# A change to a kernel

A Trainium2 kernel in raw Bass for eight cores. Each change is traced through the code before it is run; then its result is given, and at the end why.

## The inputs

From the reference program:

~~~python
D_MODEL = 1024
BATCH = 8
SEQ = 2048
DEPTH = 4
DEC_BATCH = 128
DEC_SEQ = 1
PAST_LEN = 16384
PAGE_SIZE = 128
N_META = 16
D_CONV = D_MODEL
CONV_A_WIDTH = 3
CONV_A_GROUPS = 16
D_RNN = D_MODEL
RG_HEADS = 16
RG_HEAD_DIM = D_RNN // RG_HEADS
CONV_B_WIDTH = 4
RG_C = 8.0
D_FF = 2816
FFN_CONV_WIDTH = 3
EPS = 1e-6
D_IN = 3 * D_CONV + 2 * D_RNN + 2 * D_MODEL
kernel_name = "hybrid_shortconv_rglru_convffn_meta_step"
def setup_inputs(seed: int = 0) -> dict:
    key = jax.random.key(seed)
    ks = jax.random.split(key, 40)
    f32 = jnp.float32
    nrm = lambda k, shape, s: jax.random.normal(k, shape, f32) * s
    u = jax.random.uniform(ks[30], (DEPTH, D_RNN), f32, 0.9, 0.999)
    s = u ** (1.0 / RG_C)
    rg_lambda = jnp.log(s) - jnp.log1p(-s)
    return {
        "x_prompt": nrm(ks[0], (BATCH, SEQ, D_MODEL), 1.0),
        "x_sample": nrm(ks[1], (DEC_BATCH, DEC_SEQ, D_MODEL), 1.0),
        "state_conv_a": nrm(ks[2], (DEPTH, DEC_BATCH, CONV_A_WIDTH - 1, D_CONV), 1.0),
        "state_conv_b": nrm(ks[3], (DEPTH, DEC_BATCH, CONV_B_WIDTH - 1, D_RNN), 1.0),
        "state_rglru": nrm(ks[4], (DEPTH, DEC_BATCH, D_RNN), 0.5),
        "state_conv_ffn": nrm(ks[5], (DEPTH, DEC_BATCH, FFN_CONV_WIDTH - 1, D_FF), 1.0),
        "meta_tokens": nrm(ks[6], (N_META, D_MODEL), 1.0),
        "norm_mix": 1.0 + nrm(ks[7], (DEPTH, D_MODEL), 0.02),
        "norm_ffn": 1.0 + nrm(ks[8], (DEPTH, D_MODEL), 0.02),
        "norm_final": 1.0 + nrm(ks[9], (D_MODEL,), 0.02),
        "w_in": nrm(ks[10], (DEPTH, D_MODEL, D_IN), D_MODEL ** -0.5),
        "b_gate": nrm(ks[11], (DEPTH, 2 * D_MODEL), 0.02),
        "conv_a_w": nrm(ks[12], (DEPTH, CONV_A_WIDTH, D_CONV), CONV_A_WIDTH ** -0.5),
        "w_a_out": nrm(ks[13], (DEPTH, D_CONV, D_MODEL), D_CONV ** -0.5),
        "conv_b_w": nrm(ks[14], (DEPTH, CONV_B_WIDTH, D_RNN), CONV_B_WIDTH ** -0.5),
        "conv_b_b": nrm(ks[15], (DEPTH, D_RNN), 0.02),
        "rg_w_a": nrm(ks[16], (DEPTH, RG_HEADS, RG_HEAD_DIM, RG_HEAD_DIM), RG_HEAD_DIM ** -0.5),
        "rg_b_a": nrm(ks[17], (DEPTH, D_RNN), 0.02),
        "rg_w_x": nrm(ks[18], (DEPTH, RG_HEADS, RG_HEAD_DIM, RG_HEAD_DIM), RG_HEAD_DIM ** -0.5),
        "rg_b_x": nrm(ks[19], (DEPTH, D_RNN), 0.02),
        "rg_lambda": rg_lambda,
        "w_b_out": nrm(ks[20], (DEPTH, D_RNN, D_MODEL), D_RNN ** -0.5),
        "w_o": nrm(ks[21], (DEPTH, D_MODEL, D_MODEL), D_MODEL ** -0.5),
        "ffn_w_up": nrm(ks[22], (DEPTH, D_MODEL, D_FF), D_MODEL ** -0.5),
        "ffn_w_gate": nrm(ks[23], (DEPTH, D_MODEL, D_FF), D_MODEL ** -0.5),
        "ffn_conv_w": nrm(ks[24], (DEPTH, FFN_CONV_WIDTH, D_FF), FFN_CONV_WIDTH ** -0.5),
        "ffn_conv_b": nrm(ks[25], (DEPTH, D_FF), 0.02),
        "ffn_w_down": nrm(ks[26], (DEPTH, D_FF, D_MODEL), D_FF ** -0.5),
    }
~~~

## The kernel

This version passes the check below. Parts that the changes do not touch are left out, as marked.

~~~python
from contextlib import ExitStack
import numpy as np
import concourse.bass as bass
import concourse.mybir as mybir
from concourse.bass_utils import run_bass_kernel_spmd
F32 = mybir.dt.float32
BF16 = mybir.dt.bfloat16
AF = mybir.ActivationFunctionType
ALU = mybir.AluOpType
L = 4
D = 1024
DC = 8
DFF = 2816
FC = 22
DIN = 7168
NMETA = 16
SEQ = 2048
NS = 16
NTOK = NMETA + SEQ + NS
NG = 3
NU = L * NG
GT = 704
TILE = (352, 352, 336)
NPR = (704, 704, 656)
EPS = 1e-6
NV = 208
V_G1, V_G2, V_BG, V_CAW, V_CBW, V_CBB, V_RBA, V_RBX, V_LAM, V_FCW, V_FCB = (
    0, 8, 16, 32, 56, 88, 96, 104, 112, 120, 186)
def build_nc():
    nc = bass.Bass("TRN2", target_bir_lowering=False)
    def din(name, shape):
        return nc.dram_tensor(name, list(shape), F32, kind="ExternalInput").ap()
    def dout(name, shape):
        return nc.dram_tensor(name, list(shape), F32, kind="ExternalOutput").ap()
# ... lines 35 to 55 left out
    with ExitStack() as st:
        def sbt(name, shape, dt):
            return st.enter_context(nc.sbuf_tensor(name, list(shape), dt))
        def sem(name):
            return st.enter_context(nc.semaphore(name))
# ... lines 61 to 93 left out
        wm = sbt("wm", [128, 4 * 4096], BF16)
# ... lines 95 to 118 left out
        psa = st.enter_context(nc.psum_tensor("psa", [128, 8, 512], F32))
        UNITS = [(l, g) for l in range(L) for g in range(NG)]
        def nt_of(u):
            return TILE[u % NG]
        def wide(u):
            return 2 * TILE[u % NG]
        def bank(b, u):
            return psa[:, b, 0:nt_of(u)]
        def pair(p, u):
            return psa[:, 2 * p:2 * p + 2, 0:nt_of(u)]
        def two(ap):
            return ap.rearrange("p (t n) -> p t n", t=2)
        def xcols(u, c, t=None):
            g0 = (u % NG) * GT
            if t is None:
                return x_sb[:, c, g0:g0 + wide(u)]
            return x_sb[:, c, g0 + t * nt_of(u):g0 + (t + 1) * nt_of(u)]
        def tcols(u, t):
            return slice(t * nt_of(u), (t + 1) * nt_of(u))
# ... lines 138 to 143 left out
        d_R = [sem(f"d_R{j}") for j in range(4)]
        d_h = [sem("d_h0"), sem("d_h1")]
        d_sta, d_stb, d_sth, d_stf = (sem(n) for n in ("d_sta", "d_stb", "d_sth", "d_stf"))
        o_y, o_oa, o_ob, o_oh, o_of = (sem(n) for n in ("o_y", "o_oa", "o_ob", "o_oh", "o_of"))
        o_sha, o_shb, o_shf = (sem(n) for n in ("o_sha", "o_shb", "o_shf"))
        m_st, m_s2, m_g, m_x, m_C, m_h, m_B, m_r, m_i = (
            sem(n) for n in ("m_st", "m_s2", "m_g", "m_x", "m_C", "m_h", "m_B", "m_r", "m_i"))
        m_ma, m_mb, m_ya, m_yb, m_o, m_u, m_gt, m_dn = (
            sem(n) for n in ("m_ma", "m_mb", "m_ya", "m_yb", "m_o", "m_u", "m_gt", "m_dn"))
        a_pro, a_sq1, a_sq2, a_ln, a_rstd = (sem(n) for n in ("a_pro", "a_sq1", "a_sq2", "a_ln", "a_rstd"))
        a_G, a_xr, a_C, a_cb, a_ca, a_xcb, a_t, a_A, a_ti, a_M = (
            sem(n) for n in ("a_G", "a_xr", "a_C", "a_cb", "a_ca", "a_xcb", "a_t", "a_A", "a_ti", "a_M"))
        a_ga, a_gb, a_u, a_cf, a_si = (sem(n) for n in ("a_ga", "a_gb", "a_u", "a_cf", "a_si"))
        v_pro, v_c0, v_hn, v_ua, v_cb, v_ca, v_ya, v_M, v_B1, v_B2, v_H, v_yb = (
            sem(n) for n in ("v_pro", "v_c0", "v_hn", "v_ua", "v_cb", "v_ca", "v_ya", "v_M", "v_B1", "v_B2",
                             "v_H", "v_yb"))
        v_pa, v_pb, v_mix, v_xo, v_cf, v_zz, v_x6, v_ys, v_sum = (
            sem(n) for n in ("v_pa", "v_pb", "v_mix", "v_xo", "v_cf", "v_zz", "v_x6", "v_ys", "v_sum"))
        p_hb, p_ha, p_hf, p_sb, p_sa, p_sf, p_m1, p_y, p_ys, p_sh, p_hs, p_hist, p_ca, p_M, p_q = (
            sem(n) for n in ("p_hb", "p_ha", "p_hf", "p_sb", "p_sa", "p_sf", "p_m1", "p_y", "p_ys", "p_sh", "p_hs", "p_hist", "p_ca", "p_M", "p_q"))
        VPRO = 17
# ... lines 165 to 176 left out
        def whole_rank(u, kind):
            extra = sum(1 for w in range(NU - 1) if UNITS[w][0] == L - 1 and (w + 1 < u if kind == 1 else w < u))
            return (u if kind == 1 else u + 2) + extra
        def sq1_count(u, kind, j):
            return 4 * whole_rank(u, kind) + j + 1
        def sum_count(u, kind, j):
            return 9 * (whole_rank(u, kind) - 1) + (2 * j + 1 if j < 4 else 9)
        def last_taken(u, kind):
            return st_rank[(u, kind, 0)]
        def hn1_count(u):
            return 24 * u + 16
        def hn2_count(u, t):
            return 24 * u + 24 + 8 * t
        def steps(u, c, rows, per, extra=1):
            return per * (rows * u + c) + extra * (rows * (u // NG) + (c if u % NG == NG - 1 else 0))
        HIST = 13
        def hs_count(i):
            u, c = divmod(i, DC)
            return (u // NG) * 3 * DC + (3 * (c + 1) if u % NG == NG - 1 else 0)
        def squares2_rows(n):
            return [zz[:, FC - 2, 0:n], zz[:, FC - 1, 0:n], fine[:, 2, :].bitcast(BF16)[:, 0:n]]
        def squares2(u, o, t):
            return yab[:, (8 + o) * (GT // 2):(8 + o) * (GT // 2) + nt_of(u)]
        SEQ = (0, 1, 2, 3, 0, 1, 2, 3, 0, 1, 2, 3, 1, 2, 0, 1, 2, 0, 1, 2, 3)
        RP = [wm[:, 4096 * j:4096 * (j + 1)] for j in range(4)]
        SP = [wm[:, 8192 * j:8192 * j + 5120] for j in range(2)]
        HALF = [wm[:, 8192 * j + 5120:8192 * j + 5120 + FC * 128] for j in range(2)]
        def ring_value(u, k):
            return 16 * (SEQ.count(SEQ[k]) * u + SEQ[:k + 1].count(SEQ[k]))
        def w1_value(u, c):
            return 16 * (4 * u + c // 2 + 1)
        def last_down(o):
            value = 16 * (o // 4 + 1)
            j = (o % 4) // 2
            if o % 2 == 0:
                return HALF[j], d_h[j], 16 * 4 * (NU - 1) + value
            return SP[j][:, 0:FC * 128], d_S[j], 16 * 4 * NU + value
        with nc.Block() as block:
            @block.tensor
            def _(pe):
                def group(out, lhs, rhs, first=True, last=True):
                    ins = None
                    for k in range(len(lhs)):
                        ins = pe.matmul(out, lhs[k], rhs[k], start=(first and k == 0),
                                        stop=(last and k == len(lhs) - 1))
                    return ins
                def stats(b, u, t, sq):
                    group(bank(b, u), [ones_bf[:]] * DC, [sq[:, c, tcols(u, t)] for c in range(DC)]).then_inc(m_st, 1)
                def stats_of_halves(b, u, kind, t):
                    if t == 0:
                        pe.wait_ge(v_sum, sum_count(u, kind, 4))
                    group(bank(b, u), [ones_bf[:]] * 2, [halves[:, h, tcols(u, t)] for h in range(2)]).then_inc(m_st, 1)
                def both(p, u, W, src):
                    for t in range(2):
                        ins = group(bank(2 * p + t, u), [W(k) for k in range(DC)],
                                    [src[:, k, tcols(u, t)] for k in range(DC)])
                    return ins
                def down(u, o, p, place):
                    W6 = place.rearrange("p (kc j) -> p kc j", kc=FC)
                    for t in range(2):
                        ins = group(bank(2 * p + t, u), [W6[:, kk, :] for kk in range(FC)],
                                    [zz[:, kk, tcols(u, t)] for kk in range(FC)])
                    ins.then_inc(m_dn, 1)
                def mixers_front(u, c, W1):
                    i = DC * u + c
                    if u == 0:
                        pe.wait_ge(d_piece[c % 2], 16 * ((c + 1) // 2))
                    else:
                        pe.wait_ge(d_S[c % 2], w1_value(u, c))
                    if c == 0:
                        pe.wait_ge(v_hn, hn1_count(u))
                        pe.wait_ge(a_u, FC * u)
                        pe.wait_ge(a_ln, norm_rank[(u, 1, 1)] + 1)
                    else:
                        pe.wait_ge(v_ua, i)
                    both(0, u, W1(3), hn1).then_inc(m_x, 1)
                    if c == 0:
                        pe.wait_ge(v_zz, FC * u - 1 if u else 0)
                    else:
                        pe.wait_ge(a_t, i)
                    both(1, u, W1(4), hn1).then_inc(m_g, 1)
                    if u > 0:
                        pe.wait_ge(d_h[c % 2], 16 * (4 * (u - 1) + c // 2 + 1))
                        if c == 0:
                            pe.wait_ge(v_zz, FC * u)
                        else:
                            pe.wait_ge(a_ti, i)
                        down(u - 1, c, 2, HALF[c % 2])
                    if u == 0:
                        pe.wait_ge(d_S[c % 2], w1_value(0, c))
                        pe.wait_ge(a_xr, i + 1)
                        both(0, u, W1(2), hn1).then_inc(m_h, 1)
                    if c == 0:
                        pe.wait_ge(v_zz, FC * u)
                    else:
                        pe.wait_ge(v_ya, i)
                    both(3, u, W1(1), hn1).then_inc(m_C, 1)
                def heads(b, gate, u, c, t, swapped):
                    for h in range(2):
                        rows = slice(64 * h, 64 * h + 64)
                        to = 64 * (1 - h if swapped else h)
                        ins = pe.matmul(psa[to:to + 64, b, 0:nt_of(u)], rgw[rows, gate, c, rows], xcb[rows, tcols(u, t)],
                                        start=True, stop=True, tile_position=(64 * h, to))
                    return ins
                def idle(times):
                    for j in range(times):
                        pe.matmul(psa[:, 3, 0:128], ones_bf[:], ones_bf[:], start=True, stop=True)
                def first_chunk(W1):
                    def one(b, s, t, from_norm=False):
                        for k in range(DC):
                            if from_norm:
                                pe.wait_ge(v_hn, DC * t + k + 1)
                            ins = pe.matmul(bank(b, 0), W1(s)(k), hn1[:, k, tcols(0, t)], start=(k == 0), stop=(k == DC - 1))
                        return ins
                    idle(14)
                    pe.wait_ge(d_w0[0], 16)
                    pe.wait_ge(a_ln, 1)
                    for k in range(DC):
                        pe.wait_ge(v_hn, k + 1)
                        pe.matmul(bank(0, 0), W1(3)(k), hn1[:, k, tcols(0, 0)], start=(k == 0), stop=(k == DC - 1))
                        if k < DC - 1:
                            idle(2)
                    pe.wait_ge(a_sq1, 4)
                    stats(1, 0, 1, sq1)
                    pe.wait_ge(d_w0[1], 16)
                    one(2, 4, 0)
                    pe.wait_ge(d_w0[2], 16)
                    one(6, 1, 0)
                    one(4, 2, 0)
                    pe.wait_ge(a_ln, 2)
                    one(1, 3, 1, from_norm=True).then_inc(m_x, 1)
                    one(3, 4, 1).then_inc(m_g, 1)
                    one(7, 1, 1).then_inc(m_C, 1)
                    one(5, 2, 1).then_inc(m_h, 1)
                    pe.wait_ge(d_S[0], 16)
                    pe.wait_ge(a_C, 1)
                    both(3, 0, W1(0), hn1).then_inc(m_B, 1)
                def stage1(u):
                    l, g = UNITS[u]
                    for c in range(DC):
                        i = DC * u + c
                        v = SP[c % 2].rearrange("p (kc s j) -> p kc s j", kc=DC, s=5)
                        def W1(s):
                            return lambda k: v[:, k, s, :]
                        if u == 0 and c == 0:
                            first_chunk(W1)
                        else:
                            mixers_front(u, c, W1)
                        if u > 0:
                            pe.wait_ge(a_xr, i + 1)
                            both(0, u, W1(2), hn1).then_inc(m_h, 1)
                        if c == 0 and g == 0:
                            pe.wait_ge(d_rgw, 16 * (l + 1))
                        pe.wait_ge(a_xcb, i + 1)
                        pe.wait_ge(a_G, i + 1)
                        if u == 0:
                            for t in range(2):
                                ins = group(bank(2 + t, u), [rgw[:, 0, c, :]], [xcb[:, tcols(u, t)]])
                            ins.then_inc(m_r, 1)
                            if c > 0:
                                pe.wait_ge(a_ti, i)
                            else:
                                pe.wait_ge(v_ua, 1)
                            for t in range(2):
                                ins = group(bank(4 + t, u), [rgw[:, 1, c, :]], [xcb[:, tcols(u, t)]])
                            ins.then_inc(m_i, 1)
                        else:
                            pe.wait_ge(v_x6, DC * (u - 1) + c + 1)
                            for t in range(2):
                                r = heads(2 + t, 0, u, c, t, False)
                                ins = heads(4 + t, 1, u, c, t, True)
                            r.then_inc(m_r, 1)
                            ins.then_inc(m_i, 1)
                        if i > 0:
                            pe.wait_ge(a_C, i + 1)
                            both(3, u, W1(0), hn1).then_inc(m_B, 1)
                def stage2(u):
                    last_norm = u > 0 and UNITS[u - 1][0] == L - 1
                    def W2(m, s):
                        v = RP[SEQ[m]].rearrange("p (kc s j) -> p kc s j", kc=DC, s=4)
                        return lambda k: v[:, k, s, :]
                    def front(m):
                        i = DC * u + m
                        p = 0 if m == 0 else 2
                        pe.wait_ge(d_R[SEQ[m]], ring_value(u, m))
                        if m == 0:
                            pe.wait_ge(v_ua, DC * u + DC)
                        elif m == 1:
                            pe.wait_ge(a_ti, DC * u + DC)
                        else:
                            pe.wait_ge(a_ga, i)
                        both(p, u, W2(m, 2), hn1).then_inc(m_ma, 1)
                        if m == 0:
                            pe.wait_ge(a_t, DC * u + DC)
                        elif m == 1:
                            pe.wait_ge(v_ya, DC * u + DC)
                        else:
                            pe.wait_ge(a_gb, i)
                        both(p + 1, u, W2(m, 3), hn1).then_inc(m_mb, 1)
                    def back(m):
                        i = DC * u + m
                        if m == 0:
                            pe.wait_ge(a_ga, i + 1)
                            pe.wait_ge(v_ya, DC * u + DC)
                        else:
                            pe.wait_ge(v_pa, i)
                        if m == 4 and last_norm:
                            pe.wait_ge(a_ln, norm_rank[(u - 1, 3, 1)] + 1)
                        both(0, u, W2(m, 0), ya).then_inc(m_ya, 1)
                        if m == 0:
                            pe.wait_ge(a_gb, i + 1)
                            pe.wait_ge(v_yb, DC * u + DC)
                        else:
                            pe.wait_ge(v_pb, i)
                        both(1, u, W2(m, 1), yb).then_inc(m_yb, 1)
                    front(0)
                    for m in range(DC):
                        if m + 1 < DC:
                            front(m + 1)
                        back(m)
                        if m == 3 and last_norm:
                            pe.wait_ge(v_pa, DC * u + 4)
                            for t in range(2):
                                stats_of_halves(t, u - 1, 3, t)
                def stage3(u):
                    W3 = [RP[SEQ[k]].rearrange("p (kc j) -> p kc j", kc=DC) for k in (8, 9)]
                    def out(b, o, t, k0, k1):
                        return group(bank(b, u), [W3[o // 4][:, k, (o % 4) * 128:(o % 4 + 1) * 128] for k in range(k0, k1)],
                                     [mixed[:, k, tcols(u, t)] for k in range(k0, k1)], first=k0 == 0, last=k1 == DC)
                    x0 = 16 * u
                    pe.wait_ge(d_R[SEQ[8]], ring_value(u, 8))
                    pe.wait_ge(a_ga, DC * u + DC)
                    pe.wait_ge(a_gb, DC * u + DC)
                    pe.wait_ge(v_mix, DC * u + DC - 1)
                    for o in range(4):
                        out(4 + o, o, 0, 0, DC - 1)
                    pe.wait_ge(v_mix, DC * u + DC)
                    for o in range(4):
                        out(4 + o, o, 0, DC - 1, DC).then_inc(m_o, 1)
                    pe.wait_ge(d_R[SEQ[9]], ring_value(u, 9))
                    for o in range(4, 8):
                        out(o - 4, o, 0, 0, DC).then_inc(m_o, 1)
                    for o in range(4):
                        pe.wait_ge(v_xo, x0 + o + 1)
                        out(4 + o, o, 1, 0, DC).then_inc(m_o, 1)
                        if o == 1:
                            pe.wait_ge(a_sq2, x0 + 8)
# ... lines 424 to 429 left out
                def stage5(u):
                    x0 = 16 * u
                    def W5(f, s):
                        k = 10 + f // 2
                        v = RP[SEQ[k]].rearrange("p (kc s j) -> p kc s j", kc=DC, s=2)
                        return lambda kk: v[:, kk, s, (f % 2) * 128:(f % 2 + 1) * 128]
                    def one(b, W, t, from_norm=False):
                        for k in range(DC):
                            if from_norm:
                                pe.wait_ge(v_hn, hn2_count(u, t) - DC + k + 1)
                            ins = pe.matmul(bank(b, u), W(k), hn2[:, k, tcols(u, t)], start=(k == 0), stop=(k == DC - 1))
                        return ins
# ... lines 442 to 464 left out
                    def up(f):
                        if f % 2 == 0:
                            pe.wait_ge(d_R[SEQ[10 + f // 2]], ring_value(u, 10 + f // 2))
                        pe.wait_ge(a_u, FC * u + f - 1)
                        both((2 * f) % 4, u, W5(f, 0), hn2).then_inc(m_u, 1)
                    def gate(f):
                        pe.wait_ge(v_zz, FC * u + f - 1)
                        both((2 * f + 1) % 4, u, W5(f, 1), hn2).then_inc(m_gt, 1)
                    up(2)
# ... lines 474 to 493 left out
                for o in range(DC):
# ... lines 495 to 498 left out
                    if o == 0:
                        pe.wait_ge(a_u, FC * u + FC)
                        pe.wait_ge(v_zz, FC * u + FC - 2)
                        for t in range(2):
                            group(bank(2 * p + t, u), [W6[:, kk, :] for kk in range(FC - 2)],
                                  [zz[:, kk, tcols(u, t)] for kk in range(FC - 2)], last=False)
                        pe.wait_ge(v_zz, FC * u + FC)
                        for t in range(2):
                            ins = group(bank(2 * p + t, u), [W6[:, kk, :] for kk in range(FC - 2, FC)],
                                        [zz[:, kk, tcols(u, t)] for kk in range(FC - 2, FC)], first=False)
                        ins.then_inc(m_dn, 1)
                    else:
                        if o >= 4:
                            pe.wait_ge(v_x6, DC * u + o - 3)
                        down(u, o, p, place)
                pe.wait_ge(v_x6, DC * u + 6)
                for t in range(2):
                    for c in range(DC):
# ... lines 517 to 521 left out
            def _(act):
                LNEXP, GELU, EXP, SQRT, SIGM, SILU = (
# ... lines 524 to 526 left out
                def square1(u, kind, j):
                    g0 = (u % NG) * GT
                    r = 2 * (j % 2)
                    if j >= 2:
                        act.wait_ge(v_sum, sum_count(u, kind, j - 2))
                    elif whole_rank(u, kind) > 1:
                        act.wait_ge(v_sum, 9 * (whole_rank(u, kind) - 2) + 2 * (j + 2) + 1)
                    act.activation(wide_sq[:, r:r + 2, 0:wide(u)], x_sb[:, 2 * j:2 * j + 2, g0:g0 + wide(u)],
                                   AF.Square).then_inc(a_sq1, 1)
                def rstd_of(b, u, kind, t):
                    rank = norm_rank[(u, kind, t)]
                    rows = (rstd2 if kind == 2 else rstd1)[:, tcols(u, t)]
                    if kind == 2:
                        act.wait_ge(m_s2, 2 * u + t + 1)
                    else:
                        act.wait_ge(m_st, st_rank[(u, kind, t)] + 1)
                    act.activation(rows, bank(b, u), AF.Ln, bias=epsv[:, 0:1]).then_inc(a_ln, 1)
                    act.wait_ge(a_ln, rank + 1)
                    act.activation(rows, rows, AF.Exp, scale=-0.5).then_inc(a_rstd, 1)
                def stage1(u):
                    l, g = UNITS[u]
                    n = NPR[g]
                    W = wide(u)
                    last = g == NG - 1
                    def copy_C(c):
                        i = DC * u + c
                        act.wait_ge(m_C, i + 1)
                        if i > 0:
                            act.wait_ge(v_ya, i)
                        act.copy(two(bC[:, 0:W]), pair(3, u)).then_inc(a_C, 1)
                    def root(c):
                        i = DC * u + c
                        if u == 0:
                            act.wait_ge(p_M, i + 1)
                        else:
                            act.wait_ge(v_M, i + 1 - DC)
                        act.activation(bM[:, 0:W], bM[:, 0:W], AF.Sqrt, bias=onev[:, 0:1], scale=-1.0).then_inc(a_M, 1)
                    for c in range(DC):
# ... lines 565 to 597 left out
                        A, B = (rowA[c % 2], rowB[c % 2]) if u == 0 else (bA, bB)
# ... lines 599 to 608 left out
                        if u == 0:
                            act.activation(two(B[:, 0:W]), pair(2, u), AF.Tanh, bias=hbx[:, l, c:c + 1],
                                           scale=0.5).then_inc(a_ti, 1)
                        else:
                            for h in range(2):
                                there = slice(64 * (1 - h), 64 * (1 - h) + 64)
                                here = slice(64 * h, 64 * h + 64)
                                ins = act.activation(two(bB[here, 0:W]), psa[there, 4:6, 0:nt_of(u)], AF.Tanh,
                                                     bias=hbx[here, l, c:c + 1], scale=0.5)
                            ins.then_inc(a_ti, 1)
                        table(EXP)
                        act.wait_ge(a_t, i + 1)
# ... lines 621 to 625 left out
                def stage2(u):
                    l, g = UNITS[u]
                    W = wide(u)
                    last_norm = u > 0 and UNITS[u - 1][0] == L - 1
                    for m in range(DC):
                        i = DC * u + m
                        q = m % 2
                        p = 0 if m == 0 else 2
                        act.wait_ge(m_ma, i + 1)
                        if m >= 2:
                            act.wait_ge(v_mix, i - 1)
                        elif m == 0:
                            act.wait_ge(v_ya, DC * u + DC)
                            act.wait_ge(v_B1, DC * u + DC)
                        else:
                            act.wait_ge(v_H, DC * u + DC)
                            act.wait_ge(p_hs, hs_count(DC * u + DC - 1))
                        act.activation(two(gA[q][:, 0:W]), pair(p, u), AF.Sigmoid,
                                       bias=vecs[:, l, V_BG + m:V_BG + m + 1]).then_inc(a_ga, 1)
                        act.wait_ge(m_mb, i + 1)
                        act.activation(two(gB[q][:, 0:W]), pair(p + 1, u), AF.Sigmoid,
                                       bias=vecs[:, l, V_BG + 8 + m:V_BG + 9 + m]).then_inc(a_gb, 1)
                        if last_norm and m in (1, 2):
                            if m == 1:
                                act.wait_ge(v_x6, DC * u)
                            square1(u - 1, 3, 2 * m - 2)
                            square1(u - 1, 3, 2 * m - 1)
                        if last_norm and m == 4:
                            act.wait_ge(p_sb, steps(u + 1, 0, DC, 1))
                            table(LNEXP)
                            for t in range(2):
                                rstd_of(t, u - 1, 3, t)
                            table(SIGM)
                        if 3 <= m < 7 and u + 1 < NU:
                            if m == 3 and u < 2:
                                act.wait_ge(d_x[u + 1], 64)
                            square1(u + 1, 1, m - 3)
                    table(LNEXP)
                def stage3(u):
                    def square2(t, o):
                        n = nt_of(u)
                        act.wait_ge(v_xo, 16 * u + 8 * t + o + 1)
                        if t == 1:
                            out = squares2(u, o, 1)
                        else:
                            if o >= 4:
                                act.wait_ge(p_q, 5 * u + (1, 2, 2, 4)[o - 4])
                            out = squares2_rows(n)[2] if o == DC - 1 else fine[:, (0, 1, 2, 3, 0, 2, 1)[o], 0:n]
                        act.activation(out, xcols(u, o, t), AF.Square).then_inc(a_sq2, 1)
# ... lines 675 to 689 left out
                def stage5(u):
                    l, g = UNITS[u]
                    n = NPR[g]
                    W = wide(u)
                    last = g == NG - 1
                    def gate(f):
                        act.wait_ge(v_cf, steps(u, f + 1, FC, 2))
                        act.activation(bV[f % 2][:, 0:W], bV[f % 2][:, 0:W], AF.Silu).then_inc(a_si, 1)
                    table(SILU)
                    for f in range(FC):
# ... lines 700 to 710 left out
                        if f >= 2:
                            act.wait_ge(v_zz, i - 1)
                        tf = vecs[:, l, V_FCW + 3 * f:V_FCW + 3 * f + 1]
                        fb = vecs[:, l, V_FCB + f:V_FCB + f + 1]
# ... lines 715 to 740 left out
                for o in range(DC):
                    act.wait_ge(v_x6, DC * u + o + 1)
                    act.activation(sq2[:, o, 0:wide(u)], xcols(u, o), AF.Square).then_inc(a_sq2, 1)
                for t in range(2):
# ... lines 745 to 750 left out
            def _(dve):
                def scale1(u, c):
                    l = UNITS[u][0]
                    if c == 0:
                        dve.wait_ge(a_rstd, norm_rank[(u, 1, 1)] + 1)
                    dve.scalar_tensor_tensor(hn1[:, c, 0:wide(u)], xcols(u, c), vecs[:, l, V_G1 + c:V_G1 + c + 1],
                                             rstd1[:, 0:wide(u)], ALU.mult, ALU.mult).then_inc(v_hn, 1)
                def scale2(u, t, c):
                    l = UNITS[u][0]
                    if c == 0:
                        dve.wait_ge(a_rstd, norm_rank[(u, 2, t)] + 1)
                    dve.scalar_tensor_tensor(hn2[:, c, tcols(u, t)], xcols(u, c, t), vecs[:, l, V_G2 + c:V_G2 + c + 1],
                                             rstd2[:, tcols(u, t)], ALU.mult, ALU.mult).then_inc(v_hn, 1)
                def scale3(u, c):
                    if c == 0:
                        dve.wait_ge(a_rstd, norm_rank[(u, 3, 1)] + 1)
                        dve.wait_ge(d_gf, 16)
                    dve.scalar_tensor_tensor(xcols(u, c), xcols(u, c), gfin[:, c:c + 1], rstd1[:, 0:wide(u)], ALU.mult,
                                             ALU.mult).then_inc(v_ys, 1)
                def sum_piece(u, kind, j):
                    W = wide(u)
# ... lines 772 to 780 left out
                    if j == 3:
# ... lines 782 to 785 left out
                        dve.tensor_tensor(halves[:, 1, 0:W], ssum[:, 0:W], halves[:, 0, 0:W], ALU.subtract).then_inc(v_sum, 1)
                def down_add(u, o, p):
                    dve.wait_ge(m_dn, DC * u + o + 1)
                    xo = two(xcols(u, o))
                    dve.tensor_tensor(xo, pair(p, u), xo, ALU.add).then_inc(v_x6, 1)
                def stage1(u):
                    l, g = UNITS[u]
                    n = NPR[g]
                    W = wide(u)
                    last = g == NG - 1
                    def product(c):
                        i = DC * u + c
                        dve.wait_ge(m_h, i + 1)
                        dve.wait_ge(a_C, i + 1)
                        if i > 0:
                            dve.wait_ge(p_sa, steps(u, c, DC, 1))
                            dve.wait_ge(v_ca, steps(u, c, DC, 2))
                        dve.tensor_tensor(two(bua[:, 2:2 + W]), two(bC[:, 0:W]), pair(0 if i > 0 else 2, u), ALU.mult).then_inc(v_ua, 1)
                    def gated(c):
                        i = DC * u + c
                        B = rowB[c % 2] if u == 0 else bB
                        dve.wait_ge(a_ti, i + 1)
                        dve.scalar_tensor_tensor(B[:, 0:W], B[:, 0:W], 1.0, bxc[:, 0:W], ALU.add,
                                                 ALU.mult).then_inc(v_B1, 1)
                    def decay(c):
                        i = DC * u + c
                        gated(c)
                        dve.wait_ge(a_A, i + 1)
                        dve.tensor_tensor(bM[:, 0:W], bA[:, 0:W], bA[:, 0:W], ALU.mult).then_inc(v_M, 1)
                    def recur(c):
                        i = DC * u + c
                        dve.wait_ge(a_M, i + 1)
                        if g == 0:
                            dve.wait_ge(p_m1, DC * l + c + 1)
                        A, B = (rowA[c % 2], rowB[c % 2]) if u == 0 else (bA, bB)
                        dve.wait_ge(v_B1, i + 1)
                        dve.scalar_tensor_tensor(B[:, 0:W], B[:, 0:W], 0.5, bM[:, 0:W], ALU.mult,
                                                 ALU.mult).then_inc(v_B2, 1)
                        dve.wait_ge(v_B2, i + 1)
                        if i > 0:
                            dve.wait_ge(p_sh, i)
                            dve.wait_ge(p_hs, hs_count(i - 1))
                            dve.wait_ge(v_yb, i)
                        if g == 0:
                            dve.tensor_tensor_scan(bH[:, 0:n], A[:, 0:n], B[:, 0:n], 0.0, ALU.mult,
                                                   ALU.add).then_inc(v_H, 1)
                        else:
                            dve.wait_ge(p_sh, DC * (u - 1) + c + 1)
                            dve.tensor_tensor_scan(bH[:, 0:n], bA[:, 0:n], bB[:, 0:n], car_h[:, c:c + 1],
                                                   ALU.mult, ALU.add).then_inc(v_H, 1)
                        dve.wait_ge(v_H, i + 1)
                        dve.wait_ge(a_G, i + 1)
                        if last:
                            dve.wait_ge(p_hs, hs_count(i) - 1)
                        if c == 0:
                            dve.wait_ge(p_sf, steps(u, 0, FC, 1))
                        dve.tensor_tensor(yb[:, c, 0:W], bG[c % 2][:, 0:W], bH[:, 0:W], ALU.mult).then_inc(v_yb, 1)
                    for c in range(DC):
                        i = DC * u + c
                        tb = [vecs[:, l, V_CBW + 4 * c + k:V_CBW + 4 * c + k + 1] for k in range(4)]
                        ta = [vecs[:, l, V_CAW + 3 * c + k:V_CAW + 3 * c + k + 1] for k in range(3)]
                        if u > 0 and c > 0:
                            decay(c - 1)
                        nb = steps(u, c, DC, 3)
                        dve.wait_ge(a_cb, steps(u, c + 1, DC, 1, 0))
                        if last:
                            if c == 0:
                                dve.wait_ge(p_hist, HIST * (l + 1))
                            dve.scalar_tensor_tensor(bxc[:, n:n + NS], bxr[:, n + 3:n + 3 + NS], tb[3],
                                                     sb_in[:, c, 0, :], ALU.mult, ALU.add).then_inc(v_cb, 1)
                            nb += 1
                        for k in range(1, 4):
                            if k > 1:
                                dve.wait_ge(v_cb, nb)
                            dve.scalar_tensor_tensor(bxc[:, 0:n], bxr[:, k:k + n], tb[k], bxc[:, 0:n], ALU.mult,
                                                     ALU.add).then_inc(v_cb, 1)
                            nb += 1
                        if c > 0:
                            recur(c - 1)
                        if u > 0:
                            down_add(u - 1, c, 2)
                        product(c)
                        if u == 0:
                            gated(c)
                        na = steps(u, c, DC, 2)
                        if u == 0:
                            dve.wait_ge(p_ca, i + 1)
                        else:
                            dve.wait_ge(a_ca, i + 1 - DC)
                        if last:
                            dve.scalar_tensor_tensor(bC[:, n:n + NS], bua[:, n + 2:n + 2 + NS], ta[2],
                                                     sa_in[:, c, 0, :], ALU.mult, ALU.add).then_inc(v_ca, 1)
                            na += 1
                        for k in range(1, 3):
                            if k > 1:
                                dve.wait_ge(v_ca, na)
                            dve.scalar_tensor_tensor(bC[:, 0:n], bua[:, k:k + n], ta[k], bC[:, 0:n], ALU.mult,
                                                     ALU.add).then_inc(v_ca, 1)
                            na += 1
                        dve.wait_ge(m_B, i + 1)
                        dve.wait_ge(v_ca, na)
                        dve.tensor_tensor(two(ya[:, c, 0:W]), pair(3, u), two(bC[:, 0:W]), ALU.mult).then_inc(v_ya, 1)
                    if u > 0:
                        decay(DC - 1)
                    recur(DC - 1)
                    if u == 0:
                        dve.wait_ge(d_vec, 32)
                def stage2(u):
                    W = wide(u)
                    last_norm = u > 0 and UNITS[u - 1][0] == L - 1
                    for m in range(DC):
                        i = DC * u + m
                        q = m % 2
                        dve.wait_ge(m_ya, i + 1)
                        dve.wait_ge(a_ga, i + 1)
                        dve.tensor_tensor(two(gA[q][:, 0:W]), two(gA[q][:, 0:W]), pair(0, u), ALU.mult).then_inc(v_pa, 1)
                        dve.wait_ge(m_yb, i + 1)
                        dve.wait_ge(a_gb, i + 1)
                        dve.tensor_tensor(two(gB[q][:, 0:W]), two(gB[q][:, 0:W]), pair(1, u), ALU.mult).then_inc(v_pb, 1)
                        dve.wait_ge(v_pb, i + 1)
                        dve.tensor_tensor(mixed[:, m, 0:W], gA[q][:, 0:W], gB[q][:, 0:W], ALU.add).then_inc(v_mix, 1)
                        if last_norm and m in (1, 2):
                            sum_piece(u - 1, 3, 2 * m - 2)
                            sum_piece(u - 1, 3, 2 * m - 1)
                        if 3 <= m < 7 and u + 1 < NU:
                            sum_piece(u + 1, 1, m - 3)
                        if last_norm and m >= 5:
                            for c in range(3 * (m - 5), min(3 * (m - 4), DC)):
                                scale3(u - 1, c)
                def stage3(u):
                    def add(t, o):
                        b = (4, 5, 6, 7, 0, 1, 2, 3)[o] if t == 0 else (4, 5, 6, 7, 1, 3, 5, 7)[o]
                        dve.wait_ge(m_o, 16 * u + 8 * t + o + 1)
                        xo = xcols(u, o, t)
                        dve.tensor_tensor(xo, bank(b, u), xo, ALU.add).then_inc(v_xo, 1)
                    for o in range(DC):
                        add(0, o)
                    for o in range(3):
                        add(1, o)
                    for o in range(3, DC):
                        scale2(u, 0, o - 3)
                        add(1, o)
                    for c in range(5, DC):
                        scale2(u, 0, c)
                    dve.wait_ge(v_xo, 16 * u + 16)
                    for c in range(DC):
                        scale2(u, 1, c)
                def stage5(u):
                    l, g = UNITS[u]
                    n = NPR[g]
                    W = wide(u)
                    last = g == NG - 1
                    def gate(f):
                        i = FC * u + f
                        dve.wait_ge(m_gt, i + 1)
                        dve.wait_ge(a_si, i + 1)
                        dve.tensor_tensor(two(zz[:, f, 0:W]), two(bV[f % 2][:, 0:W]), pair((2 * f + 1) % 4, u),
                                          ALU.mult).then_inc(v_zz, 1)
                    for f in range(FC):
                        q = f % 2
                        tf = [vecs[:, l, V_FCW + 3 * f + k:V_FCW + 3 * f + k + 1] for k in range(3)]
                        if f > 0:
# ... lines 948 to 985 left out
                    dve.wait_ge(v_pro, at + 1)
                    dve.tensor_scalar(tp, tp, coef, None, ALU.add).then_inc(v_pro, 1)
                    at += 2
                dve.wait_ge(v_pro, 14)
                dve.scalar_tensor_tensor(tmpv[1], tp, 2.0, tu, ALU.mult, ALU.mult)
                dve.tensor_scalar(tmpv[2], tmpv[0], 0.0, None, ALU.max).then_inc(v_pro, 1)
                dve.wait_ge(v_pro, 15)
                dve.tensor_tensor(tmpv[2], tmpv[2], tmpv[1], ALU.add).then_inc(v_pro, 1)
                dve.wait_ge(v_pro, 16)
                dve.tensor_scalar(sc05[:], tmpv[2], -4.0, None, ALU.mult).then_inc(v_pro, 1)
                dve.wait_ge(v_pro, VPRO)
                dve.wait_ge(d_vec, 16)
                for t in range(2):
                    dve.wait_ge(a_rstd, t + 1)
                    for c in range(DC):
                        dve.scalar_tensor_tensor(hn1[:, c, tcols(0, t)], xcols(0, c, t), vecs[:, 0, V_G1 + c:V_G1 + c + 1],
                                                 rstd1[:, tcols(0, t)], ALU.mult, ALU.mult).then_inc(v_hn, 1)
                for u in range(NU):
                    stage1(u)
                    stage2(u)
                    stage3(u)
                    stage5(u)
                u = NU - 1
                for o in range(DC):
                    down_add(u, o, o % 4)
                dve.wait_ge(v_x6, DC * NU)
                for c in range(DC - 2):
                    scale3(u, c)
            @block.gpsimd
            def _(pool):
                def load1(u, c):
                    s = c % 2
                    if c >= 2:
                        pool.wait_ge(m_B, DC * u + c - 1)
                    elif u > 0:
                        pool.wait_ge(m_gt, FC * u - (4 if c == 0 else 0))
                    pool.dma_start(out=SP[s], in_=W1r[UNITS[u][0], c]).then_inc(d_S[s], 16)
                def load1_first(c, piece):
                    place = SP[c % 2].rearrange("p (kc s j) -> p kc s j", kc=DC, s=5)
                    src = W1r[0, c].rearrange("p (kc s j) -> p kc s j", kc=DC, s=5)
                    if c >= 2:
                        pool.wait_ge(m_B, c - 1)
                    if piece == 0:
                        pool.dma_start(out=place[:, :, 3:5, :], in_=src[:, :, 3:5, :]).then_inc(d_piece[c % 2], 16)
                    else:
                        pool.dma_start(out=place[:, :, 0:3, :], in_=src[:, :, 0:3, :]).then_inc(d_S[c % 2], 16)
                def load6(u, o):
                    if o < 2:
                        pool.wait_ge(m_gt, FC * u + (FC - 4 if o == 0 else FC))
                    else:
                        pool.wait_ge(m_dn, DC * u + o - 1)
                    pool.dma_start(out=HALF[o % 2], in_=W6r[UNITS[u][0], o]).then_inc(d_h[o % 2], 16)
                def ring(u, k):
                    l = UNITS[u][0]
                    s = SEQ[k]
                    if k < 4:
                        pool.wait_ge(m_B, DC * u + (7 if k < 2 else 8))
                    else:
                        j = max(j for j in range(k) if SEQ[j] == s)
                        if j < 8:
                            pool.wait_ge(m_yb, DC * u + j + 1)
                        elif j < 10:
                            pool.wait_ge(m_o, 16 * u + (12 if j == 8 else 16))
                        else:
                            pool.wait_ge(m_gt, FC * u + 2 * (j - 9))
                    src = W2r[l, k] if k < 8 else W3r[l, k - 8] if k < 10 else W5r[l, k - 10]
                    pool.dma_start(out=RP[s], in_=src).then_inc(d_R[s], 16)
                def stage3(u):
                    n = nt_of(u)
                    r = [fine[:, j, 0:n] for j in range(4)]
                    sums = squares2_rows(n)
                    at = 5 * u
                    pool.wait_ge(a_sq2, 16 * u + 2)
                    pool.tensor_tensor(r[1], r[1], r[0], ALU.add).then_inc(p_q, 1)
                    pool.wait_ge(a_sq2, 16 * u + 3)
                    pool.wait_ge(p_q, at + 1)
                    pool.tensor_tensor(sums[0], r[1], r[2], ALU.add).then_inc(p_q, 1)
                    pool.wait_ge(a_sq2, 16 * u + 5)
                    pool.tensor_tensor(r[3], r[3], r[0], ALU.add).then_inc(p_q, 1)
                    pool.wait_ge(a_sq2, 16 * u + 6)
                    pool.wait_ge(p_q, at + 3)
                    pool.tensor_tensor(r[3], r[3], r[2], ALU.add).then_inc(p_q, 1)
                    pool.wait_ge(a_sq2, 16 * u + 7)
                    pool.wait_ge(p_q, at + 4)
                    pool.tensor_tensor(sums[1], r[3], r[1], ALU.add).then_inc(p_q, 1)
                def halo(u, buf, w, car, done):
                    if u % NG == 0:
                        pool.memset(buf[:, 0:w], 0.0).then_inc(done, 1)
                    else:
                        pool.tensor_copy(buf[:, 0:w], car).then_inc(done, 1)
                def stage1(u):
                    l, g = UNITS[u]
                    n = NPR[g]
                    last = g == NG - 1
                    def decay0(c):
                        pool.wait_ge(a_A, c + 1)
                        if c > 0:
                            pool.wait_ge(v_B2, c)
                        A = rowA[c % 2]
                        pool.tensor_tensor(bM[:, 0:wide(u)], A[:, 0:wide(u)], A[:, 0:wide(u)], ALU.mult).then_inc(p_M, 1)
                    def after_scan(c):
                        i = DC * u + c
                        if g == 0:
                            pool.wait_ge(a_M, i + 1)
                            pool.memset(bM[:, 0:1], 1.0).then_inc(p_m1, 1)
                        if last:
                            hs = bH[:, n:n + NS]
                            if c == 0:
                                pool.wait_ge(d_sth, 16 * (l + 1))
                                if l > 0:
                                    pool.wait_ge(o_oh, 16 * l)
                            pool.wait_ge(a_A, i + 1)
                            pool.wait_ge(v_yb, i)
                            pool.tensor_tensor(hs, bA[:, n:n + NS], sh_in[:, c, :], ALU.mult).then_inc(p_hs, 1)
                            pool.wait_ge(v_B2, i + 1)
# ... lines 1101 to 1107 left out
                    def halo_b(c):
                        i = DC * u + c
                        if i > 0:
                            pool.wait_ge(v_cb, steps(u, c, DC, 3))
                            pool.wait_ge(p_sb, steps(u, c, DC, 1))
                        if c == 0:
                            pool.wait_ge(v_hn, hn1_count(u))
                        halo(u, bxr, 3, car_b[:, c, :], p_hb)
# ... lines 1116 to 1162 left out
                    def weight(at, rows, width, k):
                        w = vecs[:, l, at:at + rows * width].rearrange("p (c k) -> p c k", k=width)
                        return w[:, :, k:k + 1].to_broadcast([128, rows, NS])
                    def mul(s, at, rows, width, k):
                        pool.tensor_tensor(s[:, :, k, :], s[:, :, k, :], weight(at, rows, width, k),
                                           ALU.mult).then_inc(p_hist, 1)
                    def add(s, more):
                        pool.tensor_tensor(s[:, :, 0, :], s[:, :, 0, :], more, ALU.add).then_inc(p_hist, 1)
# ... lines 1171 to 1247 left out
                for o in range(2, DC):
# ... lines 1249 to 1251 left out
                    else:
                        pool.wait_ge(m_dn, DC * u + o - 3)
                    pool.dma_start(out=place, in_=W6r[L - 1, o]).then_inc(on, 16)
                pool.wait_ge(d_gf, 16)
                pool.wait_ge(v_x6, DC * NU)
                pool.wait_ge(a_sq2, 16 * NU + DC)
                for c in range(DC - 2, DC):
# ... lines 1259 to 1264 left out
            def _(sp):
# ... lines 1266 to 1273 left out
                for l in range(L):
# ... lines 1275 to 1283 left out
                    else:
# ... lines 1285 to 1288 left out
                        for j in range(4):
                            sp.wait_ge(v_zz, 3 * j + 2)
                            sp.dma_start(out=x_sb[:, 2 * j:2 * j + 2, 2 * GT:NTOK],
                                         in_=xT_v[:, 2 * j:2 * j + 2, 2 * GT:NTOK]).then_inc(d_x[2], 16)
# ... lines 1293 to 1323 left out
_NC_CACHE = {}
def _fm(v, nch):
    v = np.asarray(v)
    lead = v.shape[:-1]
    r = v.reshape(lead + (nch, 128))
    nd = r.ndim
    perm = (nd - 1, nd - 2) + tuple(range(nd - 2))
    return np.ascontiguousarray(r.transpose(perm))
def kernel(x_prompt, x_sample, state_conv_a, state_conv_b, state_rglru, state_conv_ffn,
# ... lines 1333 to 1400 left out
    R = res.results
# ... lines 1402 to 1411 left out
    def tm(a):
        Lh, P, nch, r = a.shape
        return a.transpose(0, 3, 2, 1).reshape(Lh, r, nch * P)
# ... lines 1415 to 1439 left out
~~~

## The check

Each version is built for the chip and then run in the instruction-level simulator with its race detector on. The run must end, and the outputs must be finite and agree with the reference within bounds. A version can fail by a data race, a semaphore race, a deadlock, NaN or inf, wrong values, a read of memory that it has not written, or a refusal by the build. The simulator fills memory that was never written with NaN and refuses most reads of bytes that still belong to an earlier tile.

## Change 1, to the kernel above

~~~diff
--- before.py
+++ after.py
@@ -255,13 +255,6 @@
                     else:
                         pe.wait_ge(a_t, i)
                     both(1, u, W1(4), hn1).then_inc(m_g, 1)
-                    if u > 0:
-                        pe.wait_ge(d_h[c % 2], 16 * (4 * (u - 1) + c // 2 + 1))
-                        if c == 0:
-                            pe.wait_ge(v_zz, FC * u)
-                        else:
-                            pe.wait_ge(a_ti, i)
-                        down(u - 1, c, 2, HALF[c % 2])
                     if u == 0:
                         pe.wait_ge(d_S[c % 2], w1_value(0, c))
                         pe.wait_ge(a_xr, i + 1)
@@ -341,7 +334,8 @@
                                 ins = group(bank(4 + t, u), [rgw[:, 1, c, :]], [xcb[:, tcols(u, t)]])
                             ins.then_inc(m_i, 1)
                         else:
-                            pe.wait_ge(v_x6, DC * (u - 1) + c + 1)
+                            if c > 0:
+                                pe.wait_ge(v_x6, DC * (u - 1) + c)
                             for t in range(2):
                                 r = heads(2 + t, 0, u, c, t, False)
                                 ins = heads(4 + t, 1, u, c, t, True)
@@ -350,6 +344,10 @@
                         if i > 0:
                             pe.wait_ge(a_C, i + 1)
                             both(3, u, W1(0), hn1).then_inc(m_B, 1)
+                        if u > 0:
+                            pe.wait_ge(d_h[c % 2], 16 * (4 * (u - 1) + c // 2 + 1))
+                            pe.wait_ge(a_ti, i + 1)
+                            down(u - 1, c, 2, HALF[c % 2])
                 def stage2(u):
                     last_norm = u > 0 and UNITS[u - 1][0] == L - 1
                     def W2(m, s):
@@ -363,6 +361,7 @@
                             pe.wait_ge(v_ua, DC * u + DC)
                         elif m == 1:
                             pe.wait_ge(a_ti, DC * u + DC)
+                            pe.wait_ge(v_x6, DC * u)
                         else:
                             pe.wait_ge(a_ga, i)
                         both(p, u, W2(m, 2), hn1).then_inc(m_ma, 1)
@@ -846,6 +845,7 @@
                         ta = [vecs[:, l, V_CAW + 3 * c + k:V_CAW + 3 * c + k + 1] for k in range(3)]
                         if u > 0 and c > 0:
                             decay(c - 1)
+                            down_add(u - 1, c - 1, 2)
                         nb = steps(u, c, DC, 3)
                         dve.wait_ge(a_cb, steps(u, c + 1, DC, 1, 0))
                         if last:
@@ -862,8 +862,6 @@
                             nb += 1
                         if c > 0:
                             recur(c - 1)
-                        if u > 0:
-                            down_add(u - 1, c, 2)
                         product(c)
                         if u == 0:
                             gated(c)
@@ -887,6 +885,7 @@
                         dve.tensor_tensor(two(ya[:, c, 0:W]), pair(3, u), two(bC[:, 0:W]), ALU.mult).then_inc(v_ya, 1)
                     if u > 0:
                         decay(DC - 1)
+                        down_add(u - 1, DC - 1, 2)
                     recur(DC - 1)
                     if u == 0:
                         dve.wait_ge(d_vec, 32)
@@ -1040,6 +1039,8 @@
                     s = SEQ[k]
                     if k < 4:
                         pool.wait_ge(m_B, DC * u + (7 if k < 2 else 8))
+                        if u > 0 and k % 2 == 1:
+                            pool.wait_ge(m_dn, DC * (u - 1) + (7 if k < 2 else 8))
                     else:
                         j = max(j for j in range(k) if SEQ[j] == s)
                         if j < 8:
~~~

### Trace

1. The hunks in order.
 - PE `mixers_front`: removes the d_h wait, the v_zz/a_ti waits and `down(u - 1, c, 2, HALF[c % 2])` (banks 4 and 5).
 - PE `stage1`: the wait before `heads` goes from v_x6 >= 8(u-1)+c+1 to 8(u-1)+c, and only for c > 0.
 - PE `stage1`: after the W1(0) product, adds the d_h wait, a_ti >= i+1 and the same `down`.
 - PE `stage2.front(1)`: adds v_x6 >= 8u.
 - DVE `stage1`: `down_add(u-1, c-1, 2)` comes after `decay(c-1)`; the call before `product(c)` goes; a last call follows `decay(7)`.
 - Pool `ring`: for k = 1 and k = 3 with u > 0, adds m_dn >= 8(u-1)+7 or +8.

2. Do banks 4 and 5 stay exclusive at c = 0? For u = 1, c = 0, `heads(4 + t, 1, ...)` is now the first user after stage 5. Earlier in stage 5, odd f put `up` on pair 2, and f = 21 is the last. `mixers_front` keeps `pe.wait_ge(a_u, FC * u)` at c == 0, so all 22 evacuations are done, provided a_u marks the reads of `up`. The removed v_zz >= 22 wait is also still met before W1(1) goes to pair 3. The remaining gate evacuations are therefore complete too.

3. First trips in full, u = 1. Chunk 0 (i = 8): heads write 4 and 5, m_i; ACT reads `psa[there, 4:6, ...]` twice and increments a_ti on the second. ACT is strict FIFO, so the second completion covers the first. PE waits a_ti >= 9, then `down(0, 0)` overwrites with start set, and m_dn becomes 1. DVE reads pair 2 in iteration 1 after m_dn >= 1, and v_x6 becomes 1. Chunk 1's heads wait v_x6 >= 1. The a_ti wait for chunk 0 stands earlier on the PE queue. Middle, c = 4: heads wait v_x6 >= 4, which means adds 0..3. Last, c = 7: heads wait v_x6 >= 7, `down(0, 7)` makes m_dn 8, and the add after `decay(7)` makes v_x6 8.

4. After chunk 7, who writes banks 4 and 5? `front(0)` uses p = 0, pairs 0 and 1. `front(1)` uses p = 2 and now waits a_ti >= 8u+8 and v_x6 >= 8u, which is 8 for u = 1: exactly the last add. Pair 3 holds the other product. For u = 0 the wait is 0 and passes at once.

5. Is the DVE add legal in its new place? `tensor_tensor(xo, pair(p, u), xo, ALU.add)` has one PSUM input and an SBUF output, unchanged. The call passes u-1, so the width is that unit's in `down` as well: `bank(2 * p + t, u)` with u-1. For u-1 = 2 both use 336 columns; for u-1 = 0 both use 352. They match.

6. Does anyone read x of unit u-1 before the later add? In stage 2, `square1(u - 1, 3, ...)` follows `act.wait_ge(v_x6, DC * u)`; `sum_piece` and `scale3` follow on DVE through stage 2. `square1(u + 1, 1, ...)` reads group (u+1)%3, which differs from (u-1)%3. The adds also write different columns from those of unit u. Counts of v_x6 keep one increment per o in the same order, so existing thresholds mean the same thing.

7. Does zz live long enough? `down(u-1, 7)` now reads all 22 rows at the end of stage 1. Printed writers of zz in unit u are the stage 3 rows from `squares2_rows` and the stage 5 gates. Pool's first such write follows a_sq2 of unit u, behind v_xo, behind m_o; the matmuls for m_o come after every `down` on PE, and matmuls complete in program order. Any zz alias among the left-out allocations is not visible.

8. Weight space. `wm` elements: HALF[0] = 5120..7936, HALF[1] = 13312..16128; RP[1] = 4096..8192, RP[3] = 12288..16384. The old order put down(6) before m_B of chunk 6, so m_B >= 8u+7 protected HALF[0]. Now down follows m_B, so that no longer holds. For k = 1 the new wait m_dn >= 8(u-1)+7 means down(0..6) finished, and the last even c is 6. For k = 3, +8 covers c = 7 on HALF[1]. RP[0] = 0..4096 and RP[2] = 8192..12288 touch only SP[0] and SP[1], read by W1 products; their m_B waits still follow the last W1 use. With u = 0 there is no down. `load6` for o >= 2 waits m_dn >= 8u+o-1, the completion of down(o-2), which used the same half.

9. Can the new PE wait close a cycle? PE holds m_x(c+1) and m_g(c+1) until a_ti(c). ACT's printed tanh for c sits inside loop trip c; heads(c) need a_xcb and a_G of c. Whether left-out ACT lines take the xr or G of c+1 earlier than tanh(c) is not shown; `copy_C(c+1)` could not, since the old PE already waited a_ti(c) before it. DVE trip c+1: `decay(c)` needs a_ti(c) and a_A(c), then `down_add(c)` needs m_dn, available once a_ti(c) arrives; v_M is incremented before that wait, so `root(c)` is not held back by it. Conv(c+1) comes afterwards and its m_x(c+1) follows the down on PE. No loop appears.

10. Can Pool close one? The old heads(c) waited on `down_add(c)`, which followed `recur(c-1)`, so m_B(c) already depended on Pool's `after_scan(c-1)` where `recur` waits p_m1 or p_hs. `recur(c-1)` itself stays at its place in trip c, after the conv. A plausible dependency is a_ti(c) on `recur(c-1)` through the single bB. `ring(u,1)` follows m_B of chunk 6, and if rings are called in order, `ring(u,3)` follows m_B of chunk 7, which in the old code already implied after_scan(6) where `recur` waits p_m1 or p_hs. In the new code after_scan(6) therefore still stands before ring k = 2 on Pool. `load6(o)` wants down(o-2), hence a_ti(o-2); its call place is left out. It pairs naturally with `load1(u, c)`, whose m_B wait names the same chunk o-2, but that placement is unseen.

11. Do loads arrive for the moved down? d_h >= 16(4(u-1)+c//2+1) is unchanged, and its use comes later in the chunk, so nothing is demanded earlier. At the end of trip c DVE needs m_dn(c), before `recur(c)`; the old order also had `down_add(c)` before `recur(c)`. Pool work waiting on v_yb of c gains no inverted order.

12. Weighing. No printed line shows a conflict. The riskiest new access is the ring load into RP[1] over HALF[0], closed by `pe`-driven m_dn through `pool.wait_ge(m_dn, DC * (u - 1) + (7 if k < 2 else 8))`; next is `front(1)` on banks 4 and 5, closed by `pe.wait_ge(v_x6, DC * u)`. The remaining doubt is a deadlock through unseen ACT or Pool order. The forecast is that it passes.

Verdict before the run: it passes the check (chance of passing: 84 in 100).

### Result

The version passed the check.

## Why change 1 passed

A near version failed with a data race:

~~~text
RaceCondition: Single-core race (core 0)
WRITE(wm) without proper synchronization with prior op WRITE(wm) that updates d_h0 to 64, but this WRITE only waited on d_h0 >= 48. Both are SDMA packets (numbered per (queue, engine) ring, over the whole run, in the order their producers registered them): prior is packets on SWDGE queue 0 (qPoolDynamic) engines 0,1,2,3,4,5,6,7,8,9,10,11,12,13,14,15 (#53 on engine 0); current is packets on SWDGE queue 0 (qPoolDynamic) engines 0,1,2,3,4,5,6,7,8,9,10,11,12,13,14,15 (#57 on engine 0): same ring (engine 0), but no packet from #53 up to (not including) #57 carries DMB or WB, and a bit on the later  [cut]
[cut]
~~~

From that version to this one:

~~~diff
--- before.py
+++ after.py
@@ -1040,4 +1040,6 @@
                     if k < 4:
                         pool.wait_ge(m_B, DC * u + (7 if k < 2 else 8))
+                        if u > 0 and k % 2 == 1:
+                            pool.wait_ge(m_dn, DC * (u - 1) + (7 if k < 2 else 8))
                     else:
                         j = max(j for j in range(k) if SEQ[j] == s)
~~~

The easiest place to break is `wm`: HALF[0] is elements 5120..7936 and HALF[1] 13312..16128, inside RP[1] (4096..8192) and RP[3] (12288..16384). In the passing kernel `down(u - 1, c, 2, HALF[c % 2])` stood on PE before the `m_B` of chunk c, so `ring`'s `m_B` wait also covered `down` and the `d_h` wait before it. The change puts `down` after `m_B`.

The near version had only that `m_B` wait. For u = 1, k = 1 it needs `m_B` >= 15, chunk 6. By then PE has passed the `d_h[0]` wait of `down(0, 4)`, 48, but not that of `down(0, 6)`, 64. The message gives the same pair: prior write taking `d_h0` to 64, current write ordered only by >= 48. The part of the message printed here names no source lines; likely they are `load6(0, 6)` and `ring(1, 1)`.

The added wait asks for `m_dn` >= 7, which only `down(0, 6)` supplies, itself after `d_h0` >= 64. For k = 3, `m_dn` >= 8 covers `down(0, 7)` on HALF[1]. The deciding rule comes from the code and the message; the Trainium skill's page on DMA agrees that a shared ring does not order two writes, and a completion semaphore does.

The trace in hindsight. Step 8 decided it: it saw that `m_B` no longer protected HALF[0] and closed this with the `m_dn` wait, the line whose absence raced in the near version. Step 4 rightly closed banks 4 and 5 with `v_x6` >= 8u.

Step 11 is false in "At the end of trip c DVE needs m_dn(c)": for c < 7 the `down_add` of chunk c runs inside trip c+1, after `decay(c)`; only chunk 7's follows the loop.

Steps 9 and 10 rested on left-out ACT and Pool lines, and step 10 guessed at `after_scan` and at where `load6` is called. Step 7 left possible zz aliases open. The result settles these doubts for the simulator; a run on the chip is not run.

To carry over. When a read of a buffer moves past the semaphore increment that a later overwrite waits on, check that the overwrite has a wait that covers the moved reader's completion, counted through the last reader of that slot and the load feeding it.
